# A change to a kernel

A Trainium2 kernel in raw Bass. Each change is traced through the code before it is run; then its result is given, and at the end why.

## The inputs

From the reference program:

~~~python
D_MODEL = 1024
BATCH = 1
SEQ = 1024
DEPTH = 1
NORM_EPS = 1e-6
GLA_HEADS = 4
GLA_DV = D_MODEL // GLA_HEADS
GLA_DK = GLA_DV // 2
GLA_QK = GLA_HEADS * GLA_DK
GLA_GATE_RANK = 16
GLA_GATE_NORM = 16.0
GLA_CHUNK = 16
MLSTM_HEADS = 4
MLSTM_DV = D_MODEL // MLSTM_HEADS
MLSTM_DK = MLSTM_DV // 2
MLSTM_QK = MLSTM_HEADS * MLSTM_DK
MLSTM_CHUNK = 64
MLSTM_GATE_CAP = 15.0
MLSTM_M_INIT = -1e30
GDN_HEADS = 8
GDN_DK = D_MODEL // GDN_HEADS
GDN_DV = D_MODEL // GDN_HEADS
GDN_QKV = GDN_HEADS * (2 * GDN_DK + GDN_DV)
GDN_CONV = 4
GDN_CHUNK = 64
N_BRANCHES = 3
D_FF = ((8 * D_MODEL + 3 * 256 - 1) // (3 * 256)) * 256
IN_SIZES = (GLA_QK, GLA_QK, D_MODEL, D_MODEL, GLA_GATE_RANK,
            MLSTM_QK, MLSTM_QK, D_MODEL, D_MODEL, MLSTM_HEADS, MLSTM_HEADS,
            GDN_QKV, D_MODEL, GDN_HEADS, GDN_HEADS,
            N_BRANCHES * D_MODEL)
D_IN = sum(IN_SIZES)
kernel_name = 'hybrid_gla_mlstm_gdn_adaln_block'
_drawn_inputs = setup_inputs
def setup_inputs(seed: int = 0) -> dict:
    key = jax.random.key(seed)
    ks = jax.random.split(key, 24)
    f32 = jnp.float32
    L = DEPTH
    def nrm(k, shape, scale):
        return jax.random.normal(k, shape, f32) * scale
    dt = jnp.exp(jax.random.uniform(ks[15], (L, GDN_HEADS), f32, math.log(1e-3), math.log(0.1)))
    return {
        'x': nrm(ks[0], (BATCH, SEQ, D_MODEL), 1.0),
        'c': nrm(ks[1], (BATCH, D_MODEL), 1.0),
        'ada_w': nrm(ks[2], (L, D_MODEL, 6 * D_MODEL), 0.5 * D_MODEL ** -0.5),
        'ada_b': nrm(ks[3], (L, 6 * D_MODEL), 0.02),
        'norm_mix': 1.0 + nrm(ks[4], (L, D_MODEL), 0.05),
        'norm_ffn': 1.0 + nrm(ks[5], (L, D_MODEL), 0.05),
        'w_in': nrm(ks[6], (L, D_MODEL, D_IN), D_MODEL ** -0.5),
        'gla_w_g2': nrm(ks[7], (L, GLA_GATE_RANK, GLA_QK), GLA_GATE_RANK ** -0.5),
        'gla_b_g2': nrm(ks[8], (L, GLA_QK), 0.1),
        'gla_norm': 1.0 + nrm(ks[9], (L, GLA_DV), 0.05),
        'ml_i_bias': nrm(ks[10], (L, MLSTM_HEADS), 0.1),
        'ml_f_bias': jnp.linspace(3.0, 6.0, MLSTM_HEADS, dtype=f32) + nrm(ks[11], (L, MLSTM_HEADS), 0.1),
        'ml_norm': 1.0 + nrm(ks[12], (L, MLSTM_DV), 0.05),
        'gdn_conv': nrm(ks[13], (L, GDN_CONV, GDN_QKV), GDN_CONV ** -0.5),
        'gdn_a_log': jnp.log(jax.random.uniform(ks[14], (L, GDN_HEADS), f32, 1.0, 16.0)),
        'gdn_dt_bias': dt + jnp.log(-jnp.expm1(-dt)),
        'gdn_norm': 1.0 + nrm(ks[16], (L, GDN_DV), 0.05),
        'w_out': nrm(ks[17], (L, D_MODEL, D_MODEL), D_MODEL ** -0.5),
        'w_ffn_up': nrm(ks[18], (L, D_MODEL, 2 * D_FF), D_MODEL ** -0.5),
        'w_ffn_down': nrm(ks[19], (L, D_FF, D_MODEL), D_FF ** -0.5),
        'norm_final': 1.0 + nrm(ks[20], (D_MODEL,), 0.05),
    }
def setup_inputs(seed=0):
    import zlib
    import numpy as np
    out = dict(_drawn_inputs(seed))
    spreads = {}
    factors = {'norm_mix': 3.428,
     'norm_ffn': 3.828,
     'gla_w_g2': 3.17,
     'gla_b_g2': 8.0,
     'gla_norm': 8.0,
     'ml_i_bias': 64.0,
     'ml_norm': 47.427,
     'gdn_norm': 8.0}
    for name, (base, spread) in spreads.items():
        noise = np.random.default_rng([zlib.crc32(name.encode()), seed]).standard_normal(out[name].shape)
        drawn = base * np.exp(spread * noise) if base else spread * noise
        out[name] = jnp.asarray(drawn.astype(out[name].dtype))
    for name, factor in factors.items():
        out[name] = (out[name] * factor).astype(out[name].dtype)
    return out
~~~

## The kernel

This version passes the check below. Parts that the changes do not touch are left out, as marked.

~~~python
import math
from contextlib import ExitStack
import concourse.bass as bass
from concourse import mybir
F32 = mybir.dt.float32
F32R = mybir.dt.float32r
ALU = mybir.AluOpType
ACT = mybir.ActivationFunctionType
ds = bass.ds
P = 128
D = 1024
S = 1024
EPS = 1e-6
KT = D // P
NT = S // P
GLA_H, GLA_DK, GLA_DV, GLA_RANK, GLA_GATE_NORM, SUB = 4, 128, 256, 16, 16.0, 16
ML_H, ML_DK, ML_DV, ML_CAP, ML_M_INIT = 4, 128, 256, 15.0, -1e30
GDN_H, GDN_DK, GDN_DV, GDN_TAPS = 8, 128, 128, 4
# ... lines 19 to 21 left out
_SIZES = [512, 512, D, D, GLA_RANK, 512, 512, D, D, ML_H, ML_H, 3 * D, D, GDN_H, GDN_H, 3 * D]
_NAMES = ["gla_q", "gla_k", "gla_v", "gla_r", "gla_glr", "ml_q", "ml_k", "ml_v", "ml_o", "ml_i", "ml_f",
          "gdn_qkv", "gdn_z", "gdn_a", "gdn_b", "merge"]
COL = {n: sum(_SIZES[:i]) for i, n in enumerate(_NAMES)}
D_IN = sum(_SIZES)
SMALL = GLA_RANK + 2 * ML_H + 2 * GDN_H
LEVELS = [2, 4, 8, 16, 32, 64]
HALF = S // 2
MAX_SEMS = 150
class Count:
    def __init__(self, sem, step=1):
        self.sem, self.step, self.n = sem, step, 0
# ... lines 34 to 36 left out
    def wait(self, eng):
        if self.n:
            eng.wait_ge(self.sem, self.n)
# ... lines 40 to 47 left out
def _build(ctx, nc, x, c, ada_w, ada_b, norm_mix, norm_ffn, w_in, gla_w_g2, gla_b_g2, gla_norm,
           ml_i_bias, ml_f_bias, ml_norm, gdn_conv, gdn_a_log, gdn_dt_bias, gdn_norm,
           w_out, w_ffn_up, w_ffn_down, norm_final, out):
    def sb(name, shape, dt=F32, stack=ctx):
        at_byte[name] = (nc.sbuf_base + 31) // 32 * 32
        return stack.enter_context(nc.sbuf_tensor(name, shape, dt))
# ... lines 54 to 57 left out
    def sem(name):
        if name in cleared:
            sems[name] = cleared.pop(name)
        elif name not in sems:
            spare = len(sems) + len(cleared) < MAX_SEMS
            sems[name] = ctx.enter_context(nc.semaphore(name)) if spare else cleared.pop(next(iter(cleared)))
        return sems[name]
    def end_section():
# ... lines 66 to 68 left out
        for n in nums[1:] + [None]:
            if n != prev + 1 if n is not None else True:
# ... lines 71 to 76 left out
    banks = [ctx.enter_context(nc.psum_tensor(f"bank{i}", [P, 512], F32)) for i in range(8)]
    ident = sb("ident", [P, P])
    tri = sb("tri", [P, P])
    ones = sb("ones", [P, P])
    eps = sb("eps", [P, 1])
    ln_dk = sb("ln_dk", [P, 1])
    last_row = sb("last_row", [P, P])
    neg_mask = sb("neg_mask", [P, 2, P])
# ... lines 85 to 91 stand in the diff
    conv_col = sb("conv_col", [P, GDN_TAPS * 24])
    w_raw = sb("w_raw", [P, 2, KT, P])
    inproj = ExitStack()
    A_W, B_W = ([sb(f"w{n}_{h}", [P, KT, 256], F32R) for h in ("hi", "lo")] for n in "AB")
    gdn_g = sb("gdn_g", [P, 4, NT, GDN_H], stack=inproj)
    ml_g = sb("ml_g", [P, 6, NT, ML_H], stack=inproj)
    glr_t = sb("glr_t", [GLA_RANK, S], stack=inproj)
    w_v = w_in.rearrange("(k p) n -> p k n", p=P)
    def load_half(sp, i, src):
        sp.dma_start(w_raw[:, i, :, 0:src.shape[2]], src).then_inc(sem(f"w_in{i}"), 16)
    def qk_cols(q0, k0):
        return [w_v[:, :, ds(q0, P)], w_v[:, :, ds(k0, P)]]
    def split(pool, i, buf, width, own):
        hi, lo = (w[:, :, i * width:(i + 1) * width] for w in buf)
        raw = w_raw[:, i, :, 0:width]
# ... lines 107 to 111 left out
    def token_major(bank, t, buf, n0, n1, steps, n_out=0):
# ... lines 113 to 117 left out
    def feature_major(bank, half, buf, n0, steps, n=P):
# ... lines 119 to 136 left out
    qg = part_of(rows_region, 0, S)
    kg = part_of(rows_region, 1024, S)
    vg = part_of(rows_region, 2048, NT, GLA_DV + 1)
    mg = part_of(rows_region, 4104, NT, GLA_DV)
    kt_sub = part_of(rows_region, 6152, 2, NT, P)
    kq = part_of(feat_region, 0, 2, S)
    v_t = part_of(feat_region, 2048, S)
    gdn_m = part_of(feat_region, 3072, NT, GDN_DV)
    la = part_of(feat_region, 4096, S)
    pm = part_of(feat_region, 5120, len(LEVELS), 2, P)
    pair_buf = part_of(feat_region, 6656, 20 * P)
    conv_in = mb("conv_in", [P, 2, S + GDN_TAPS - 1])
# ... lines 149 to 155 left out
    gain_g = mb("gain_g", [P, GLA_DV])
# ... lines 157 to 168 left out
    ybuf = mb("ybuf", [P, 2, 256])
    rs = mb("rs", [P, 4])
    w_g2 = mb("w_g2", [GLA_RANK, P])
    b_g2 = mb("b_g2", [P, GLA_H])
# ... lines 173 to 182 left out
    state_g = mb("state_g", [P, GLA_DV + 1])
    mh = mb("mh", [P, 6, NT])
    gabs = kt_sub[:, 1, 0:2].rearrange("p i n -> p (i n)")
    x_rows = part_of(rows_region, 0, NT, D)
    x_t = part_of(feat_region, 0, KT, S)
    t_ring = part_of(rows_region, 4104, 4, 512)
    sq_out = conv_in[:, 0, 3:3 + D]
    VEC = 48 + 3 * KT
    vec_rows = conv_in[0:VEC, 1, 8:8 + P]
    conv_rows = conv_in[0:GDN_TAPS * 24, 1, 136:136 + P]
    small_raw = conv_in[:, 1, 264:264 + KT * SMALL].rearrange("p (k n) -> p k n", k=KT)
# ... lines 194 to 202 left out
    pf = rows_region[0:SMALL, 0:S]
    rows = rows_region[0:ML_H, 1024:1024 + 3 * S].rearrange("p (a s) -> p a s", a=3)
# ... lines 205 to 221 left out
    G = banks[0:2]
    M = banks[2:8]
    class Steps:
        def __init__(self, eng, own):
            self.eng, self.own, self.counts = eng, own, {}
        def __call__(self, ins, name=None):
            n = self.counts.setdefault(name or self.own, Count(sem(name or self.own)))
            n.inc(ins)
            n.wait(self.eng)
        def free_bank(self, ins, u):
            ins.then_inc(sem(f"proj_read{u % 2}"), 1)
            self.eng.wait_ge(sem(f"proj_read{u % 2}"), u // 2 + 1)
    def gla_cols(br, f):
        q, k, v, r = (COL[n] for n in (("gla_q", "gla_k", "gla_v", "gla_r") if br == "gla" else
                                       ("ml_q", "ml_k", "ml_v", "ml_o")))
        g = COL["merge"] + (0 if br == "gla" else D)
        return [qk_cols(f * P + q, f * P + k)] + \
            [qk_cols(f * 256 + v, f * 256 + (v + P))] + \
            [qk_cols(f * 256 + (r + o), f * 256 + (g + o)) for o in (0, P)]
    def gdn_cols(h):
        o = COL["gdn_qkv"]
        return [qk_cols(h * P + o, h * P + (o + D)),
# ... lines 244 to 266 stand in the diff
        for half in range(2):
            nc.scalar.activation(h_hi[:, k, half * HALF:(half + 1) * HALF], banks[half][:], ACT.Copy) \
                .then_inc(sem("gather_hi"), 1)
    def gather_lo(dve, n, k):
        for half in range(2):
            cols = slice(half * HALF, (half + 1) * HALF)
            dve.wait_ge(sem("gather_hi"), 2 * n + half + 1)
            dve.tensor_tensor(h_lo[:, k, cols], banks[half][:], h_hi[:, k, cols].bitcast(F32), ALU.subtract) \
                .then_inc(sem("gather_lo"), 1)
# ... lines 276 to 283 stand in the diff
    W_EARLY_AT = [2 + 8 * m for m in range(W_EARLY)]
    ADA_W, ADA_SLOTS = 256, 4
    ada_ring = [over(f"ada_{n}", [P, KT, ADA_W], F32, at_byte[f"w{n}"]) for n in ("A_hi", "A_lo", "B_hi", "B_lo")]
    ada_v = ada_w.rearrange("(k p) n -> p k n", p=P)
    ADA = [(part, j) for j in range(D // ADA_W) for part in (0, 1)]
# ... lines 289 to 292 left out
    def constants_pool(pool):
# ... lines 294 to 300 left out
        fill(ident[:], 0.0)
        made.wait(pool)
        select(ident[:], [[-1, P]], 0, 1, ALU.not_equal, 1.0)
# ... lines 304 to 322 left out
    def ada_load(sp, m):
# ... lines 324 to 326 left out
        o = part * D + j * ADA_W
        sp.dma_start(ada_ring[m % ADA_SLOTS][:], ada_v[:, :, o:o + ADA_W]).then_inc(sem(f"ada_in{m % ADA_SLOTS}"), 16)
    def ada_pe(pe, m):
        slot, bank = m % ADA_SLOTS, banks[6 + m % 2]
# ... lines 331 to 338 left out
    def ada_dve(dve, step, m):
        part, j = ADA[m]
        bank = banks[6 + m % 2]
# ... lines 342 to 344 left out
        if part == 0:
            step(dve.tensor_tensor(mod_col[:, 1, cols], bank[:, 0:n], ada_b_col[:, 0, cols], ALU.add), "ada_out")
        else:
            dst = mod_col[:, 0, cols]
            step(dve.scalar_tensor_tensor(dst, bank[:, 0:n], 1.0, ada_b_col[:, 1, cols], ALU.add, ALU.add), "ada_out")
            step(dve.tensor_tensor(dst, dst, gain_col[:, 0, cols], ALU.mult))
    def prologue_sp(sp):
# ... lines 352 to 368 left out
        for i in range(GLA_H):
            sp.dma_start(b_g2[:, i:i + 1], gla_b_g2.rearrange("(n a) -> n a", a=1)[i * P:i * P + P, :]) \
                .then_inc(sem("gain_in"), 16)
    def prologue_pe(pe):
        pe.wait_ge(sem("const_made"), IDENT_MADE)
        pe.wait_ge(sem("vec_in"), 80)
        nc.tensor.transpose(banks[5][:, 0:VEC], vec_rows, ident[0:VEC, 0:VEC]).then_inc(sem("cols_up"), 1)
        nc.tensor.transpose(banks[4][:, 0:GDN_TAPS * 24], conv_rows, ident[0:96, 0:96]).then_inc(sem("cols_up"), 1)
        for g in range(2 * KT):
            half, k = divmod(g, KT)
# ... lines 379 to 381 left out
            for j in range(4):
                tp = nc.tensor.transpose(banks[g % 4][:, j * P:j * P + P], x_rows[:, 4 * half + j, k * P:k * P + P],
                                         ident[:])
            tp.then_inc(sem("xt_up"), 1)
# ... lines 386 to 389 left out
    def x_evict(eng, step, g):
        half, k = divmod(g, KT)
        eng.wait_ge(sem("xt_up"), g + 1)
        dst = x_t[:, k, half * HALF:(half + 1) * HALF]
        if g % 2 == 0:
            step(nc.scalar.activation(dst, banks[g % 4][:], ACT.Copy), "xt_act")
        else:
            step(eng.tensor_copy(dst, banks[g % 4][:]), "xt_dve")
    def prologue_act(act, step):
        A = nc.scalar.activation
        def x_norm(t):
            act.wait_ge(sem(f"rows_in{t}"), 16)
            step(A(sq_out, x_rows[:, t], ACT.Square, accum_out=ss_x[:, t:t + 1]))
            step(A(ss_x[:, t:t + 1], ss_x[:, t:t + 1], ACT.Ln, scale=1.0 / D, bias=eps[:]))
            step(A(rstd_x[:, t:t + 1], ss_x[:, t:t + 1], ACT.Exp, scale=-0.5), "x_rstd")
        act.wait_ge(sem("cols_up"), 2)
        step(A(vec_col, banks[5][:, 0:VEC], ACT.Copy))
        step(A(conv_col[:], banks[4][:, 0:GDN_TAPS * 24], ACT.Copy))
        step(A(c_sig, c_col, ACT.Exp, scale=-1.0), "c_exp")
# ... lines 409 to 425 left out
    def prologue_dve(dve, step):
# ... lines 427 to 429 left out
        def low(n):
            k, half = 2 * (n // 4) + n % 2, n // 2 % 2
            cols = slice(half * HALF, (half + 1) * HALF)
            dve.wait_ge(sem("h_hi"), n + 1)
            step(dve.tensor_tensor(h_lo[:, k, cols], t_ring[:, n % 4], h_hi[:, k, cols].bitcast(F32), ALU.subtract),
# ... lines 435 to 440 stand in the diff
        step(dve.tensor_tensor(c_act[:], c_col, c_sig, ALU.mult), "c_act")
        step(dve.tensor_copy(mod_col[:, 3], ada_b_col[:, 3]))
        step(dve.tensor_scalar(mod_col[:, 2], ada_b_col[:, 4], 1.0, None, ALU.add))
# ... lines 444 to 452 left out
        for n in range(2 * KT):
            j, q = divmod(n, 4)
# ... lines 455 to 460 left out
            step(dve.tensor_scalar(t_ring[:, n % 4], x_t[:, k, half * HALF:(half + 1) * HALF], mod_col[:, 0, k:k + 1],
                                   mod_col[:, 1, k:k + 1], ALU.mult, ALU.add), "h_full")
# ... lines 463 to 469 left out
    ROW_BANKS = ((M[3], M[4]), (M[5], M[0]))
# ... lines 471 to 475 left out
    def lead_pe(pe, b):
        if b == 11:
            pe.wait_ge(sem("pf"), 2)
            for t in range(NT):
                tp = nc.tensor.transpose(M[0][:, t * SMALL:(t + 1) * SMALL], pf[:, t * P:t * P + P],
                                         ident[0:SMALL, 0:SMALL])
            tp.then_inc(sem("lead_pe"), 1)
        elif b == 22:
# ... lines 484 to 486 left out
            for q in range(2):
                for t in range(NT):
                    src = logs_m[:, t] if q == 0 else capped[:, t, 0:ML_H]
                    tp = nc.tensor.transpose(ROW_BANKS[q][t // 4][0:ML_H, t % 4 * P:t % 4 * P + P], src, ident[:])
            tp.then_inc(sem("lead_pe"), 1)
        elif b == 28:
            pe.wait_ge(sem("lead_dve"), LEAD_DVE["m_row"])
            for t in range(NT):
                tp = nc.tensor.transpose(M[1][:, t * ML_H:(t + 1) * ML_H], rows[:, 2, t * P:t * P + P],
                                         ident[0:ML_H, 0:ML_H])
            tp.then_inc(sem("lead_pe"), 1)
# ... lines 498 to 526 left out
    def lead_dve(dve, step, b):
        tt = dve.tensor_tensor
        if b == 12:
# ... lines 530 to 532 left out
            step(tt(capped, pg[:, :, 16:24], over_tiles(gb[:, 0:8]), ALU.add), "lead_dve")
# ... lines 534 to 609 left out
        return sum(mod_part(n)[2] for n in range(i))
# ... lines 611 to 651 left out
    N_IT = GDN_H
    B1, B2, PAIR, CHUNK2, TAIL = 80, 42, 20, 5, 50
    LB = 52
    BEATS = LB + N_IT * (B1 + B2) - B2 + TAIL
    def p1(i):
        return LB + i * (B1 + B2)
    def p2(i):
        return p1(i) + B1
    def branch(i):
        return "gla" if i < GLA_H else "ml"
    groups, units, spans = [], [], []
    def add_group(halves, width, kind, n, i, r=0):
# ... lines 664 to 676 left out
        for cols, (kind, n, r) in zip(gla_cols(branch(i), i % 4), (("qk", 4, 0), ("v", NT, 0), ("rg", NT, 0),
                                                                 ("rg", NT, 1))):
# ... lines 679 to 682 left out
    N_UNITS = len(units)
# ... lines 684 to 709 left out
    def fill_unit(pe, u, s0, s1):
        g, kind, n, _, _ = units[u]
        if s0 == 0:
            if kind != "small" and first_unit[g] == u:
                pe.wait_ge(sem("w_lo"), 4 * (g + 1))
            if u >= 2:
                pe.wait_ge(sem(f"proj_read{u % 2}"), u // 2)
# ... lines 717 to 727 left out
        if kind in WIDE:
# ... lines 729 to 733 left out
    def act_unit(act, step, u):
        _, kind, n, i, r = units[u]
# ... lines 736 to 743 left out
        elif kind == "qk":
            if i:
                act.wait_ge(sem("g_y"), NT * i)
# ... lines 747 to 754 left out
        elif kind == "zg":
            if i >= 0:
                act.wait_ge(sem("g_y"), NT * i + n + 1)
# ... lines 758 to 760 left out
            act.wait_ge(sem("sig_used"), m - 2)
            if n == 0 and r == 0:
                act.wait_ge(sem("sig_used"), m)
# ... lines 764 to 769 left out
            act.wait_ge(sem("sig_used"), m - 2)
        step(nc.scalar.activation(sig[:, m % 3], mg[:, t], ACT.Exp, scale=-1.0), "zg_exp")
    def dve_unit(dve, step, u, stage):
        _, kind, n, i, r = units[u]
# ... lines 774 to 780 left out
        if stage == 0:
            if kind == "zg":
                dve.wait_ge(sem("zg_exp"), NT * (i + 1) + n + 1)
            else:
                dve.wait_ge(sem(f"proj_read{u % 2}"), u // 2 + 1)
# ... lines 786 to 795 left out
    def finish_factor(eng, m, factor, base, ex):
        eng.wait_ge(sem("sig_recip"), m + 1)
        eng.tensor_tensor(factor, base, ex, ALU.mult).then_inc(sem("sig_used"), 1)
        eng.wait_ge(sem("sig_used"), m + 1)
# ... lines 800 to 815 left out
        step(dve.tensor_tensor(lo, raw, hi.bitcast(F32), ALU.subtract), "w_lo")
# ... lines 817 to 821 left out
    def gdn_front_pe(pe, i, d, part):
# ... lines 823 to 836 left out
        elif part == 1:
            if d == 0:
                pe.wait_ge(sem("gate_pre"), i + 1)
                if i > GLA_H:
                    pe.wait_ge(sem("ml_eq"), NT * (i - GLA_H))
                    pe.wait_ge(sem("ml_w"), NT * (i - GLA_H))
# ... lines 843 to 863 left out
    def gdn_front_dve(dve, step, i, d):
        dve.wait_ge(sem("gdn_row"), PAIRS * i + d + 1)
        step(dve.tensor_tensor(wts[:].rearrange("p c (q t) -> p c q t", q=2),
                               M[1][:].rearrange("p (c q t) -> p c q t", c=2, q=2),
                               neg_mask[:].unsqueeze(1).broadcast_to([P, 2, 2, P]), ALU.add), "gdn_w")
# ... lines 869 to 873 left out
    def gdn_pe(pe, i, d, j):
# ... lines 875 to 879 left out
        if j == 1:
            pe.wait_ge(sem("gdn_xt"), 7 * D_ + 1)
            if d == 0 and i:
                pe.wait_ge(sem("g_y"), NT * i)
            for c in range(2):
                last = nc.tensor.transpose(M[3][:, c * P:c * P + P], xmt[:, c], ident[:])
# ... lines 886 to 904 left out
        elif j >= 14:
            c, s = divmod(j - 14, 3)
            t = 2 * d + c
            T = NT * i + t
            if s == 0:
# ... lines 910 to 912 left out
                mm(M[4][:, 0:P], kq[:, 0, t * P:t * P + P], state_d[:], start=True, stop=True) \
# ... lines 914 to 918 left out
            else:
                if T:
                    pe.wait_ge(sem("gdn_y"), T)
# ... lines 922 to 926 left out
    def gdn_act(act, step, i, d, j):
# ... lines 928 to 944 left out
        elif j >= 14:
            c, s = divmod(j - 14, 3)
# ... lines 947 to 950 left out
            elif s == 2:
                act.wait_ge(sem("gdn_os"), T + 1)
                if T:
                    act.wait_ge(sem("gdn_y"), T)
                if T % NT == 0 and i:
                    act.wait_ge(sem("g_y"), NT * i)
# ... lines 957 to 965 stand in the diff
        dve.wait_ge(sem("gdn_e"), D_ + 1)
        dve.wait_ge(sem("gdn_kq"), D_ + 1)
        if D_:
# ... lines 969 to 972 left out
        step(dve.tensor_tensor(xmt[:], xmt[:], ident[:].unsqueeze(1).broadcast_to([P, 2, P]), ALU.add), "gdn_xt")
    def gdn_out_dve(dve, step, i, t):
        T = NT * i + t
        dve.wait_ge(sem("gdn_rms"), T + 1)
        dve.wait_ge(sem("sig_used"), gate_no[GDN[i - 1] + 6 + t] + 1)
        y_free(dve, 2 * NT * i + t)
        step(dve.scalar_tensor_tensor(ybuf[:, t % 2, 0:P], M[5][:, 0:P], rs[:, 2:3], gdn_m[:, t], ALU.mult, ALU.mult),
             "gdn_y")
    def gdn_dve(dve, step, i, d, j):
# ... lines 982 to 999 left out
        elif j == 1:
# ... lines 1001 to 1003 left out
            step(tt(qdec[:], qdec[:], kq[:, 1, 2 * d * P:2 * (d + 1) * P].rearrange("p (c t) -> p c t", c=2),
# ... lines 1005 to 1020 left out
        elif j >= 14:
            c, s = divmod(j - 14, 3)
            t = 2 * d + c
            T = NT * i + t
            if s == 0:
                dve.wait_ge(sem("gdn_ks"), T + 1)
                dve.wait_ge(sem("gdn_kv"), D_ + 1)
                step(stt(rhs[:], M[4][:, 0:P], gq[:, 3, t:t + 1], vbeta[:, c], ALU.mult, ALU.add), "gdn_r")
            elif s == 2:
                dve.wait_ge(sem("gdn_os"), T + 1)
                step(stt(state_d[:], state_d[:], gex[:, 2, t:t + 1], M[4][:, 2 * P:3 * P], ALU.mult, ALU.add),
# ... lines 1032 to 1034 left out
    def head_pe(pe, i, r):
        if branch(i) == "gla" and r in HEAD_AT:
            n = HEAD_AT.index(r)
            if n == 0:
                pe.wait_ge(sem("g2_in"), 16 * (i + 1))
                for u in range(2):
                    pe.wait_ge(sem(f"proj_read{u}"), 1)
# ... lines 1042 to 1112 left out
    def prep_pool(pool, step, i, c):
        C = NT * i + c
        cs = slice(c * P, c * P + P)
        if c == 0:
            u = QK[i]
            for n in (2, 3):
                pool.wait_ge(sem(f"proj_read{(u + n) % 2}"), (u + n) // 2 + 1)
# ... lines 1120 to 1129 left out
    def ml_prep_pe(pe, i, c):
        C = NT * (i - GLA_H) + c
        if c == 0:
            pe.wait_ge(sem("ml_mh"), i - GLA_H + 1)
# ... lines 1134 to 1145 left out
    def ml_prep_dve(dve, step, i, c, stage):
# ... lines 1147 to 1150 left out
        else:
            dve.wait_ge(sem("ml_eq"), C - ML_C0 + 1)
            if c == 0:
                for n in (0, 1):
                    dve.wait_ge(sem(f"proj_read{(QK[i] + n) % 2}"), (QK[i] + n) // 2 + 1)
            step(dve.tensor_tensor(qd[:, C % 3], qg[:, c * P:c * P + P], qd[:, C % 3], ALU.mult), "ml_qd")
    def chunk_pe(pe, i, c, stage):
# ... lines 1158 to 1161 left out
        if stage == 0:
# ... lines 1163 to 1169 left out
            if br == "gla":
# ... lines 1171 to 1177 left out
                nc.tensor.transpose(M[2][:, 0:P], ke[:, c % 2], ident[:]).then_inc(sem("g_sc"), 1)
            else:
                mm(M[0][:, 0:P], kg[:, cs], qg[:, cs], start=True, stop=True)
                nc.tensor.transpose(M[2][:, 0:P], kg[:, cs], ident[:]).then_inc(sem("g_sc"), 1)
        else:
            pe.wait_ge(sem("g_scd"), C + 1)
            pe.wait_ge(sem("g_s"), C + i + 1)
            if C:
                pe.wait_ge(sem("g_y"), C)
# ... lines 1187 to 1194 left out
    def chunk_act(act, step, i, c, stage):
# ... lines 1196 to 1205 left out
        else:
            act.wait_ge(sem("g_os"), C + 1)
            if C:
                act.wait_ge(sem("g_y"), C)
            if c == 0:
                act.wait_ge(sem("gdn_y"), NT * (i + 1))
# ... lines 1212 to 1275 left out
    def conv_act(act, step, i, r):
        A = nc.scalar.activation
        for j in range(3):
            o = r - CONV_AT[i][j]
            e = conv_in[:, j % 2, GDN_TAPS - 1:]
            if o == 0:
# ... lines 1282 to 1287 left out
                act.wait_ge(sem(f"proj_read{(GDN[i] + 2 * j + 1) % 2}"), (GDN[i] + 2 * j + 1) // 2 + 1)
                step(A(conv_acc[:], conv_in[:, j % 2, 0:S], ACT.Copy, scale=conv_w[:, 0, j:j + 1]), "conv_tap")
# ... lines 1290 to 1298 left out
            elif o == 8 and j < 2:
                act.wait_ge(sem("conv_silu"), 2 * (i + 1) + j + 1)
                step(A((conv_acc[:], e)[j], (kq[:, 1], kq[:, 0])[j], ACT.Square), "conv_sq")
    def conv_pe(pe, i, r):
        for j in range(2):
            if r == CONV_AT[i][j] + 11:
                pe.wait_ge(sem("conv_sq"), 2 * (i + 1) + j + 1)
                if j == 0 and i >= 0:
                    pe.wait_ge(sem("gdn_y"), NT * (i + 1))
                for t in range(NT):
                    sq = (conv_acc, conv_in[:, 1, GDN_TAPS - 1:])[j]
# ... lines 1310 to 1320 left out
    def gates_dve(dve, step, i, r):
# ... lines 1322 to 1326 left out
        if r == GATES_AT[i] + 1:
# ... lines 1328 to 1332 left out
            step(stt(gq[:, 1], lnss[:, 0], -0.5, gh[:, 0], ALU.mult, ALU.add))
            step(dve.tensor_scalar(gq[:, 1], gq[:, 1], LN_DK, None, ALU.add))
            step(stt(gex[:, 0], lnss[:, 1], -0.5, gh[:, 0], ALU.mult, ALU.add))
            step(tt(gq[:, 0], gex[:, 0], gh[:, 1], ALU.add))
            step(tt(gex[:, 1], gh[:, 3], gq[:, 2], ALU.add))
# ... lines 1338 to 1341 left out
    after = {g: unit_done[u] + 1 for g, u in last_unit.items()}
    split_at = {}
    for g in range(len(groups)):
# ... lines 1345 to 1348 left out
    for b, gs in split_at.items():
        for g, h in gs:
            if g + 1 < len(groups):
# ... lines 1352 to 1356 left out
    def place(b):
        if b < LB:
            return -1, None, b - (LB - B2)
        i, r = divmod(b - LB, B1 + B2)
        if i == N_IT:
            i, r = N_IT - 1, r + B1 + B2
        return (i, r, None) if r < B1 else (i, None, r - B1)
    def chunk_at(b, offset):
        for i in range(N_IT):
            c, s = divmod(b - p2(i) - offset, CHUNK2)
# ... lines 1367 to 1372 stand in the diff
        @block.sync
        def _(sp):
            prologue_sp(sp)
            for b in range(BEATS + 1):
                i, r1, r2 = place(b)
                if r1 is not None:
                    mod_sp(sp, i, r1)
                if r1 == 0 and branch(i) == "gla":
                    if i:
                        sp.wait_ge(sem("gla_g"), 4 * i)
                    sp.dma_start(w_g2[:], gla_w_g2[:, i * P:i * P + P]).then_inc(sem("g2_in"), 16)
                if b == p1(GLA_H) + 35:
# ... lines 1385 to 1397 stand in the diff
                    if m == 0:
                        sp.wait_ge(sem("sig_used"), N_GATES)
                        sp.wait_ge(sem("gates_out"), 32)
# ... lines 1401 to 1403 left out
                    else:
                        sp.wait_ge(sem("out_split"), m)
                    sp.dma_start(w_raw[:, 1], out_v[:, :, m * P:m * P + P]).then_inc(sem("out_in"), 16)
# ... lines 1407 to 1438 stand in the diff
                if b - p2(N_IT - 1) in W_EARLY_AT:
                    m = W_EARLY_AT.index(b - p2(N_IT - 1))
                    if m == 0:
                        pool.wait_ge(sem("proj0"), N_UNITS // 2)
                        pool.wait_ge(sem("proj1"), N_UNITS // 2)
# ... lines 1444 to 1447 left out
                    step(pool.tensor_tensor(w_raw[:, 1], w_raw[:, 1], gate, ALU.mult))
                    step(pool.tensor_copy(hi, w_raw[:, 1]))
                    step(pool.tensor_tensor(lo, w_raw[:, 1], hi.bitcast(F32), ALU.subtract), "out_split")
        @block.tensor
        def _(pe):
            prologue_pe(pe)
            for b in range(BEATS):
                i, r1, r2 = place(b)
                if i < 0:
                    lead_pe(pe, b)
                if r1 is not None:
                    gdn_pe(pe, i, *divmod(r1, PAIR))
                    head_pe(pe, i, r1)
                    mod_pe(pe, i, r1)
                for offset, stage in ((SCORES, 0), (OUTPUT, 1)):
                    at_ = chunk_at(b, offset)
                    if at_:
                        chunk_pe(pe, *at_, stage)
                at_ = chunk_at(b, ML_PREP_PE)
                if at_ and branch(at_[0]) == "ml":
                    ml_prep_pe(pe, *at_)
                if r2 is not None and i < N_IT - 1:
                    conv_pe(pe, i, r2)
                    if r2 >= B2 - 4 and r2 < B2 - 1:
                        gdn_front_pe(pe, i + 1, 0, r2 - (B2 - 4))
                elif r2 is not None and r2 in EARLY_AT:
                    gather_pe(pe, EARLY_AT.index(r2), early_parts)
                for u, s0, s1 in fill[b]:
                    fill_unit(pe, u, s0, s1)
        @block.scalar
        def _(act):
            step = Steps(act, "act_step")
            nc.scalar.preload_act_table_set("natural_log_exp_and_others")
            prologue_act(act, step)
            for b in range(BEATS):
                i, r1, r2 = place(b)
# ... lines 1484 to 1487 left out
                if r2 is not None:
                    for u in units_at.get(b - 1, ()):
                        act_unit(act, step, u)
                if r1 is not None:
                    gdn_act(act, step, i, *divmod(r1, PAIR))
                    head_act(act, step, i, r1)
                for offset, stage in ((SCORES, 0), (OUTPUT, 1)):
                    at_ = chunk_at(b, offset)
                    if at_:
                        chunk_act(act, step, *at_, stage)
                at_ = chunk_at(b, ML_PREP_ACT)
                if at_ and branch(at_[0]) == "ml":
                    ml_prep_act(act, step, *at_)
                for stage in range(2):
                    at_ = chunk_at(b, PREP_ACT + stage)
                    if at_ and branch(at_[0]) == "gla":
                        prep_act(act, step, *at_, stage)
                for g, h in split_at.get(b, ()):
                    split_hi(act, step, g, h)
                if r2 is not None and i < N_IT - 1:
                    conv_act(act, step, i, r2)
                    gates_act(act, step, i, r2)
                    if r2 == B2 - 1:
                        gdn_front_act(act, step, i + 1, 0)
                elif r2 is not None and r2 in EARLY_AT:
                    n = EARLY_AT.index(r2)
                    if n == 0:
                        act.wait_ge(sem("proj0"), N_UNITS // 2)
                        act.wait_ge(sem("proj1"), N_UNITS // 2)
                    gather_hi(act, n, n)
                if r1 is not None:
                    for u in units_at.get(b - 1, ()):
                        act_unit(act, step, u)
                    if r1 in ZG_AT:
                        zg_act(act, step, i, ZG_AT.index(r1))
        @block.vector
        def _(dve):
            step = Steps(dve, "dve_step")
            prologue_dve(dve, step)
            for b in range(BEATS):
                i, r1, r2 = place(b)
# ... lines 1529 to 1532 left out
                if r1 is not None:
                    gdn_dve(dve, step, i, *divmod(r1, PAIR))
                    head_dve(dve, step, i, r1)
                    mod_dve(dve, step, i, r1)
                if r2 == 0 and i >= 0:
                    gdn_out_dve(dve, step, i, NT - 1)
                for offset, stage in ((SCORES, 0), (OUTPUT, 1), (OUTPUT + 2, 2)):
                    at_ = chunk_at(b, offset)
                    if at_:
                        chunk_dve(dve, step, *at_, stage)
                at_ = chunk_at(b, PREP_DVE)
                if at_ and branch(at_[0]) == "gla":
                    prep_dve(dve, step, *at_)
                for stage in range(2):
                    at_ = chunk_at(b, ML_PREP_DVE[stage])
                    if at_ and branch(at_[0]) == "ml":
                        ml_prep_dve(dve, step, *at_, stage)
                if r2 is not None and i < N_IT - 1:
                    gates_dve(dve, step, i, r2)
                    conv_dve(dve, step, i, r2)
                    if r2 == B2 - 2:
                        gdn_front_dve(dve, step, i + 1, 0)
                    if r2 == B2 - 1:
# ... lines 1556 to 1563 stand in the diff
                    for u in units_at.get(b - 2 - stage, ()):
                        if units[u][1] == "rg":
                            dve_unit(dve, step, u, stage)
                    if r1 is not None and r1 - 1 - stage in ZG_AT:
                        dve_unit(dve, step, GDN[i - 1] + 6 + ZG_AT.index(r1 - 1 - stage), stage)
# ... lines 1569 to 1572 left out
    mixers.close()
    inproj.close()
    x1 = sb("x1", [P, NT, D])
    gates = sb("gates", [P, 2, D])
# ... lines 1577 to 1583 stand in the diff
    rstd = sb("rstd", [P, NT], stack=out_proj)
    up_v = w_ffn_up.rearrange("(k p) n -> p k n", p=P)
    down_v = w_ffn_down.rearrange("(k p) n -> p k n", p=P)
    F_STEPS = D_FF // (2 * P)
    N_OUT = 2 * (D // 256)
# ... lines 1589 to 1591 left out
    OUT_BANKS, UP_BANKS = banks[0:6], banks[6:8]
    def tile_done(t):
        return NT + 3 * (t + 1)
    with nc.Block() as block:
        @block.sync
        def _(sp):
            for i in range(2):
                sp.dma_start(gates[:, i], gates_dram[i].partition_broadcast(P)).then_inc(sem("gates_in"), 16)
            for n in range(KT - EARLY):
                gather_sp(sp, n, EARLY + n, late_parts)
            for m in range(W_EARLY, N_OUT):
# ... lines 1603 to 1605 left out
                sp.dma_start(w_raw[:, i], out_v[:, :, m * P:m * P + P]).then_inc(sem(f"w_in{i}"), 16)
# ... lines 1607 to 1619 left out
        def _(pe):
            for n in range(KT - EARLY):
                gather_pe(pe, n, late_parts)
            pe.wait_ge(sem("gather_lo"), 2 * (KT - EARLY))
            def norm_up(t):
                for q in range(2):
# ... lines 1626 to 1628 left out
                    for j in range(4):
                        tp = nc.tensor.transpose(UP_BANKS[q][:, j * P:j * P + P],
                                                 normed[:, t % 2, (4 * q + j) * P:(4 * q + j + 1) * P], ident[:])
                    tp.then_inc(sem("norm_up"), 1)
# ... lines 1633 to 1642 left out
        def _(act):
# ... lines 1644 to 1647 left out
            for m in range(W_EARLY, N_OUT):
                act.wait_ge(sem("out_gated"), m + 1 - W_EARLY)
                i = m % 2
                nc.scalar.activation(O_W[m // 2][0][:, :, i * P:i * P + P], w_raw[:, i], ACT.Copy) \
                    .then_inc(sem("out_hi"), 1)
            for t in range(NT):
# ... lines 1654 to 1656 left out
                own.inc(nc.scalar.activation(ss[:, t:t + 1], ss[:, t:t + 1], ACT.Ln, scale=1.0 / D, bias=eps[:]))
                own.wait(act)
                nc.scalar.activation(rstd[:, t:t + 1], ss[:, t:t + 1], ACT.Exp, scale=-0.5).then_inc(sem("rstd"), 1)
                for q in range(2):
                    act.wait_ge(sem("full"), 2 * t + q + 1)
                    nc.scalar.activation(h_hi[:, 4 * q:4 * q + 4, t * P:t * P + P], full[:, q], ACT.Copy) \
                        .then_inc(sem("norm_hi"), 1)
# ... lines 1664 to 1670 stand in the diff
                i = m % 2
                dve.wait_ge(sem(f"w_in{i}"), 16 * ((m - W_EARLY) // 2 + 1))
                gate = gates[:, 0, m * P:m * P + P].unsqueeze(1).broadcast_to([P, KT, P])
                dve.tensor_tensor(w_raw[:, i], w_raw[:, i], gate, ALU.mult).then_inc(sem("out_gated"), 1)
                dve.wait_ge(sem("out_hi"), m + 1 - W_EARLY)
                hi, lo = (w[:, :, i * P:i * P + P] for w in O_W[m // 2])
                dve.tensor_tensor(lo, w_raw[:, i], hi.bitcast(F32), ALU.subtract).then_inc(sem("out_split"), 1)
# ... lines 1678 to 1684 left out
            def norm_split(t):
                for q in range(2):
# ... lines 1687 to 1693 left out
                    dve.tensor_tensor(full[:, q], full[:, q], shift, ALU.add).then_inc(sem("full"), 1)
# ... lines 1695 to 1699 left out
            for n, (t, g) in enumerate(order):
                cols = slice(g * 256, g * 256 + 256)
                dve.wait_ge(sem("proj"), n + 1)
                dve.tensor_tensor(x1[:, t, cols], x1[:, t, cols], OUT_BANKS[n % 6][:, 0:256], ALU.add) \
# ... lines 1704 to 1714 left out
    D_W = [sb(f"wD_{h}", [P, 2, D], F32R) for h in ("hi", "lo")]
    hid = [sb(f"hid_{h}", [P, 2, S], F32R) for h in ("hi", "lo")]
    e_buf = sb("e_buf", [P, 2, HALF])
    fin_gain = sb("fin_gain", [P, D])
    f_ss = sb("f_ss", [P, NT])
    f_junk = sb("f_junk", [P, D])
    f_rstd = sb("f_rstd", [P, NT])
    UP, DOWN = banks[0:4], banks[4:8]
    GROUPS = 3 * F_STEPS - 1
    def group_halves(g):
        i, n = divmod(g, 3)
# ... lines 1726 to 1728 left out
    with nc.Block() as block:
        @block.sync
        def _(sp):
            for g in range(GROUPS):
                for j, src in enumerate(group_halves(g)):
                    if g:
                        sp.wait_ge(sem("w_split"), 4 * (g - 1) + 2 * (j + 1))
                    if g % 3 == 1:
                        sp.dma_start(w_raw[:, j].rearrange("p k n -> p (k n)"), src).then_inc(sem(f"w_in{j}"), 16)
# ... lines 1738 to 1745 left out
        def _(pool):
            own, gated = Count(sem("w_split")), Count(sem("w_gated"))
            for g in range(GROUPS):
                i, n = divmod(g, 3)
# ... lines 1750 to 1755 left out
                for j in range(2):
                    pool.wait_ge(sem(f"w_in{j}"), 16 * (g + 1))
                    if n == 1:
                        raw = w_raw[:, j].rearrange("p k n -> p (k n)")
# ... lines 1760 to 1818 left out
        def _(dve):
# ... lines 1820 to 1826 left out
            for i in range(F_STEPS):
# ... lines 1828 to 1845 left out
                for n in range(2 * NT):
# ... lines 1847 to 1851 left out
                    dve.tensor_tensor(acc, acc, DOWN[n % 4][:], ALU.add).then_inc(sem("down_read"), 1)
# ... lines 1853 to 1879 left out
~~~

## The check

Each version is built for the chip and then run in the instruction-level simulator with its race detector on. The run must end, and the outputs must be finite and agree with the reference within bounds. A version can fail by a data race, a semaphore race, a deadlock, NaN or inf, wrong values, a read of memory that it has not written, or a refusal by the build. The simulator fills memory that was never written with NaN and refuses most reads of bytes that still belong to an earlier tile. The race detector takes semaphore waits and drains, with what follows from them, as order. Queue order serves between TensorE's matmuls and transposes, except in the row-tile case below; on another engine it does not order a compute instruction's write after an earlier compute instruction's read, whatever the distance. It also counts as data races, when nothing orders them, two engines on one PSUM bank and 32-partition quadrant, reads included; two matmuls from different row tiles of one tiling mode into one bank and quadrant; and two Pool instructions in which different Q7 cores both read or both write the same 16 partitions, the cores being counted from each operand's start partition. A wait on an engine's compute instruction covers its earlier compute instructions. Most reads of SBUF or PSUM bytes last written under another tensor's name are refused, padding included.

## Change 1, to the kernel above

~~~diff
--- before.py
+++ after.py
@@ -85,7 +85,7 @@
     level_mask = sb("level_mask", [P, len(LEVELS), 64])
     pair_mask = sb("pair_mask", [P, P])
     gates_dram = nc.dram_tensor("gates_scratch", (2, D), F32, kind="Internal").ap()
-    y_dram = nc.dram_tensor("y_scratch", (3, S, D), F32, kind="Internal").ap()
+    y_dram = nc.dram_tensor("y_scratch", (S, D), F32, kind="Internal").ap()
     h_hi = sb("h_hi", [P, KT, S], F32R)
     h_lo = sb("h_lo", [P, KT, S], F32R)
     mod_col = sb("mod_col", [P, 4, KT])
@@ -244,23 +244,16 @@
                 [w_v[:, :, ds(h * P + (o + 2 * D + i), 64)] for i in (0, 64)],
                 qk_cols(h * P + COL["gdn_z"], h * P + (COL["merge"] + 2 * D))]
     def gather_sp(sp, n, k, parts):
-        if n >= 2:
-            sp.wait_ge(sem("gather_up"), n - 1)
-        for b in range(3):
-            sp.dma_start(parts[n % 2][b], y_dram[b, :, k * P:k * P + P].rearrange("(t p) n -> p t n", p=P)) \
-                .then_inc(sem(f"gather_in{n % 2}"), 16)
-    def gather_sum(dve, n, parts):
-        a, b, c = parts[n % 2]
-        dve.wait_ge(sem(f"gather_in{n % 2}"), 48 * (n // 2 + 1))
-        dve.tensor_tensor(a, a, b, ALU.add).then_inc(sem("gather_two"), 1)
-        dve.wait_ge(sem("gather_two"), n + 1)
-        dve.tensor_tensor(a, a, c, ALU.add).then_inc(sem("gather_sum"), 1)
+        if n >= len(parts):
+            sp.wait_ge(sem("gather_up"), n - len(parts) + 1)
+        sp.dma_start(parts[n % len(parts)], y_dram[:, k * P:k * P + P].rearrange("(t p) n -> p t n", p=P)) \
+            .then_inc(sem(f"gather_in{n % len(parts)}"), 16)
     def gather_pe(pe, n, parts):
-        pe.wait_ge(sem("gather_sum"), n + 1)
+        pe.wait_ge(sem(f"gather_in{n % len(parts)}"), 16 * (n // len(parts) + 1))
         if n:
             pe.wait_ge(sem("gather_lo"), 2 * n)
         for t in range(NT):
-            tp = nc.tensor.transpose(banks[t // 4][:, t % 4 * P:t % 4 * P + P], parts[n % 2][0][:, t], ident[:])
+            tp = nc.tensor.transpose(banks[t // 4][:, t % 4 * P:t % 4 * P + P], parts[n % len(parts)][:, t], ident[:])
         tp.then_inc(sem("gather_up"), 1)
     def gather_hi(act, n, k):
         act.wait_ge(sem("gather_up"), n + 1)
@@ -276,8 +269,7 @@
     def by_tile(ap):
         return ap.rearrange("p (t n) -> p t n", n=P)
     EARLY = 6
-    early_parts = [(by_tile(conv_in[:, 0, 0:S]), by_tile(conv_in[:, 1, 0:S]), w_raw[:, 0]),
-                   (by_tile(kq[:, 0]), by_tile(kq[:, 1]), by_tile(v_t[:]))]
+    early_parts = [by_tile(conv_in[:, 0, 0:S]), by_tile(conv_in[:, 1, 0:S]), by_tile(la)]
     EARLY_AT = [3 + 7 * n for n in range(EARLY)]
     out_v = w_out.rearrange("(k p) n -> p k n", p=P)
     W_EARLY = 4
@@ -435,6 +427,7 @@
                  "h_lo")
         step(dve.memset(conv_in[:, :, 0:GDN_TAPS - 1], 0.0))
         step(dve.memset(cum_0[:], 0.0))
+        step(dve.memset(ybuf[:], 0.0))
         dve.wait_ge(sem("c_exp"), 1)
         step(dve.tensor_scalar(c_sig, c_sig, 1.0, None, ALU.add))
         step(dve.reciprocal(c_sig, c_sig))
@@ -957,9 +950,22 @@
                 step(A(junk[:, 0:P], M[5][:, 0:P], ACT.Square, accum_out=rs[:, 0:1]))
                 step(A(rs[:, 1:2], rs[:, 0:1], ACT.Ln, scale=1.0 / GDN_DV, bias=eps[:]))
                 step(A(rs[:, 2:3], rs[:, 1:2], ACT.Exp, scale=-0.5), "gdn_rms")
+    def stores(n):
+        heads, rest = divmod(n // 2, NT)
+        stored = sum(4 * (i == 0) + 4 * (1 <= i < GLA_H) for i in range(heads))
+        if heads == 0:
+            stored += min(rest, 4)
+        elif heads < GLA_H:
+            stored += max(rest - 4, 0)
+        return stored, n // 2 - stored
+    def stores_landed(eng, n):
+        stored, added = stores(n)
+        if stored:
+            eng.wait_ge(sem(f"y_out{n % 2}"), 16 * stored)
+        if added:
+            eng.wait_ge(sem(f"y_add{n % 2}"), 16 * added)
     def y_free(dve, n):
-        if n >= 2:
-            dve.wait_ge(sem(f"y_out{n % 2}"), 16 * (n // 2))
+        stores_landed(dve, n)
     def gdn_solve_dve(dve, step, i, d):
         D_ = PAIRS * i + d
         xmt = xmt2[d % 2]
@@ -1367,6 +1373,14 @@
             if s == 0 and 0 <= c < NT:
                 return i, c
         return None
+    def gdn_store_at(b):
+        i, r1, r2 = place(b)
+        if r2 == 1 and i >= 0:
+            return i, NT - 1
+        for t in range(NT - 1):
+            if r1 == PAIR * (t // 2) + 18 + 3 * (t % 2):
+                return i, t
+        return None
     PREP_DVE, PREP_ACT, PREP_POOL, SCORES, OUTPUT = -8, -7, -5, 1, 4
     ML_PREP_PE, ML_PREP_DVE, ML_PREP_ACT = -5, (-4, -2), -3
     with nc.Block() as block:
@@ -1385,13 +1399,10 @@
                     sp.wait_ge(sem("sig_used"), ML_GATE0)
                     sp.dma_start(gain_g[:], ml_norm.partition_broadcast(P)).then_inc(sem("ml_gain"), 16)
                 for n in range(EARLY):
-                    if b == (p2(N_IT - 1) + EARLY_AT[n] - 12 if n > 1 else p1(N_IT - 1) + 50 + 31 * n):
+                    if b == p1(N_IT - 1) + 40 if n < 3 else b == p2(N_IT - 1) + EARLY_AT[n - 3] + 2:
                         if n == 0:
-                            sp.wait_ge(sem("w_lo"), 4 * len(groups))
                             for q in range(2):
-                                sp.wait_ge(sem(f"y_out{q}"), 16 * NT * (N_IT - 1))
-                        if n == 1:
-                            sp.wait_ge(sem("gdn_y"), NT * N_IT)
+                                stores_landed(sp, 2 * NT * (N_IT - 1) + q)
                         gather_sp(sp, n, n, early_parts)
                 if b - p2(N_IT - 1) in W_EARLY_AT:
                     m = W_EARLY_AT.index(b - p2(N_IT - 1))
@@ -1407,32 +1418,38 @@
                 for g, h in load_at.get(b, ()):
                     sp.wait_ge(sem("w_lo"), 4 * (g - 1) + 2 * (h + 1))
                     load_half(sp, h, groups[g][0][h])
-                if r1 is not None:
-                    for t in range(NT):
-                        if r1 == PAIR * (t // 2) + 18 + 3 * (t % 2) and t < NT - 1:
-                            sp.wait_ge(sem("gdn_y"), NT * i + t + 1)
-                            sp.dma_start(y_dram[2, t * P:t * P + P, i * P:i * P + P], ybuf[:, t % 2, 0:P]) \
-                                .then_inc(sem(f"y_out{t % 2}"), 16)
-                if r2 == 1 and i >= 0:
-                    t = NT - 1
+                at_ = gdn_store_at(b)
+                if at_ and at_[0] == 0:
+                    i, t = at_
                     sp.wait_ge(sem("gdn_y"), NT * i + t + 1)
-                    sp.dma_start(y_dram[2, t * P:t * P + P, i * P:i * P + P], ybuf[:, t % 2, 0:P]) \
-                        .then_inc(sem(f"y_out{t % 2}"), 16)
+                    sp.dma_start(y_dram[t * P:t * P + P, 0:GLA_DV], ybuf[:, t % 2]).then_inc(sem(f"y_out{t % 2}"), 16)
                 at_ = chunk_at(b, OUTPUT + 3)
-                if at_:
+                if at_ and 1 <= at_[0] < GLA_H:
                     i, t = at_
-                    f = i % 4
                     sp.wait_ge(sem("g_y"), NT * i + t + 1)
-                    sp.dma_start(y_dram[i // GLA_H, t * P:t * P + P, f * GLA_DV:(f + 1) * GLA_DV], ybuf[:, t % 2]) \
+                    sp.dma_start(y_dram[t * P:t * P + P, i * GLA_DV:(i + 1) * GLA_DV], ybuf[:, t % 2]) \
                         .then_inc(sem(f"y_out{t % 2}"), 16)
             for q in range(2):
-                sp.wait_ge(sem(f"y_out{q}"), 16 * NT * N_IT)
+                stores_landed(sp, 2 * NT * N_IT + q)
             sp.wait_ge(sem("gates_out"), 64)
         @block.gpsimd
         def _(pool):
             constants_pool(pool)
             step = Steps(pool, "pool_step")
-            for b in range(BEATS):
+            for b in range(BEATS + 1):
+                at_ = gdn_store_at(b)
+                if at_ and at_[0]:
+                    i, t = at_
+                    pool.wait_ge(sem("gdn_y"), NT * i + t + 1)
+                    pool.dma_start(y_dram[t * P:t * P + P, i * P:i * P + P], ybuf[:, t % 2, 0:P],
+                                   accum_op=ALU.add).then_inc(sem(f"y_add{t % 2}"), 16)
+                at_ = chunk_at(b, OUTPUT + 3)
+                if at_ and not 1 <= at_[0] < GLA_H:
+                    i, t = at_
+                    f = i % 4
+                    pool.wait_ge(sem("g_y"), NT * i + t + 1)
+                    pool.dma_start(y_dram[t * P:t * P + P, f * GLA_DV:(f + 1) * GLA_DV], ybuf[:, t % 2],
+                                   accum_op=ALU.add).then_inc(sem(f"y_add{t % 2}"), 16)
                 at_ = chunk_at(b, PREP_POOL)
                 if at_ and branch(at_[0]) == "gla":
                     prep_pool(pool, step, *at_)
@@ -1556,8 +1573,6 @@
                         gdn_solve_dve(dve, step, i + 1, 0)
                 elif r2 is not None:
                     for n, e_at in enumerate(EARLY_AT):
-                        if r2 == e_at - 1:
-                            gather_sum(dve, n, early_parts)
                         if r2 == e_at + 2:
                             gather_lo(dve, n, n)
                 for stage in range(3):
@@ -1577,7 +1592,7 @@
     out_proj = ExitStack()
     O_W = [A_W, B_W] + [[sb(f"w{n}_{h}", [P, KT, 256], F32R, stack=out_proj) for h in ("hi", "lo")] for n in "EF"]
     y_parts = sb("y_parts", [P, 2, 3, S], stack=out_proj)
-    late_parts = [[by_tile(y_parts[:, n, b]) for b in range(3)] for n in range(2)]
+    late_parts = [by_tile(y_parts[:, n, 0]) for n in range(2)]
     normed, sq = y_parts[:, 0, 0:2], y_parts[:, 0, 2]
     full = y_parts[:, 1, 0].rearrange("p (q k n) -> p q k n", q=2, n=P)
     ss = sb("ss", [P, NT], stack=out_proj)
@@ -1664,7 +1679,6 @@
         @block.vector
         def _(dve):
             for m in range(KT - EARLY):
-                gather_sum(dve, m, late_parts)
                 gather_lo(dve, m, EARLY + m)
             dve.wait_ge(sem("gates_in"), 32)
             for m in range(W_EARLY, N_OUT):
~~~

### Trace

1. The diff, hunk by hunk.
 - `y_dram` shrinks from (3, S, D) to (S, D).
 - `gather_sp` issues one DMA per k, `gather_sum` goes, and `gather_pe` waits on `gather_in{n % len(parts)}`.
 - `early_parts` becomes three buffers: `conv_in` 0, `conv_in` 1, `la`.
 - The prologue gains a memset of `ybuf`.
 - `stores`, `stores_landed` and `y_free` count `y_out{q}` and `y_add{q}`.
 - `gdn_store_at` is new. Early gathers move to `p1(7)+40` and to p2(7) beats 5, 12, 19; the `w_lo` and `gdn_y` waits go.
 - Sync stores only GDN head 0 and GLA heads 1 to 3. Pool issues the rest with `accum_op=ALU.add`, and its loop gains a beat.
 - The DVE `gather_sum` calls go, and `late_parts` is two single buffers.

2. Is every column plainly stored before anything adds to it? GDN 0 stores columns 0:256, with 128:256 coming from the other half of `ybuf`. GLA 0 and GDN 1 then add there. GLA 1 stores 256:512 in p2(1); GDN 2 and 3 add in p1(2) and p1(3). GLA 2 stores 512:768; GDN 4 and 5 come later. GLA 3 stores 768:1024; GDN 6 and 7 come later. ML 4 to 7 add last. No add meets unwritten DRAM.

3. Is the extra half of `ybuf` zero when GDN 0 stores it? The new `memset(ybuf[:], 0.0)` is on DVE, and Sync waits `gdn_y`, a later DVE instruction, which covers it. GDN writes only `0:P`. The first GLA write comes at p2(0)+6, after GDN 0's tile 7 in DVE order. In slot 0 it is n=8: `divmod(4,8)` gives stored 4, added 0, so it waits `y_out0 >= 64`. Chunk 1, n=9, waits `y_out1 >= 64`. The zeros are read before GLA replaces them.

4. Counts of `stores(n)`.
 - n=2: stored 1, added 0.
 - n=10: n//2=5, stored 4, added 1.
 - n=16: stored 4, added 4.
 - n=24 (head 1, chunk 0): n//2=12, stored 4, added 8; GLA 0 gave 4 adds and GDN 1 gave 4, correct.
 - n=26: stored 5, added 8, correct.
 - n=64: stored 16, added 16.
 - n=112: stored 16, added 40.
 - n=128: stored 16, added 48, in all 64 = NT*N_IT/2*2 per slot, which matches the old final `16 * NT * N_IT`.

5. Can two accumulates, or a store and an accumulate, touch the same DRAM rows unordered? The Trainium skill's DMA page warns that an accumulate reads and later writes, so an earlier DMA's semaphore must be waited on. Row tile t always leaves from slot `t % 2`, for GDN and GLA alike. The DVE write of n waits for all n//2 earlier DMAs of that slot, then increments `gdn_y` or `g_y`, and the issuer waits on that. Example: GDN 1 tile 0 has DVE wait `y_out0 >= 64`, `y_add0 >= 64`, then `gdn_y` 9, then the Pool DMA. Same-row DMAs are thus serial.

6. Semaphore races on `y_add{q}`: at most one DMA per slot semaphore is in flight, because the next one follows the DVE wait. Sync's wait for 640 at `p1(7)+40` can be met only by the first 40, as add 41 is issued after DVE saw 640. The same holds for `y_out{q}`, whose increments all come from Sync. These close.

7. Legality of the adds. The DMA page ties accumulate to the Pool queue. Source and destination are both fp32, with no PSUM and no cast. Each destination names every element once.

8. Deadlock. `gdn_out_dve` for t=7 is at r2=0 and its DMA at r2=1; `g_y` comes at OUTPUT+2 and its DMA at OUTPUT+3. So Pool at beat b waits for DVE of beat b-1. DVE reuses a slot two chunks (10 beats) later. In p2(7), Pool at r2=2 waits for `out_in`, and Sync for `sig_used >= N_GATES`. DVE first needs an add issued after that at chunk 2, r2=16, for chunk 0's add at r2=7. The old Sync had the same block ahead of its r2=7 store, with the same deadline, and the printed Pool waits (`proj0`, `proj1`) are for PE work finished earlier. The wait lines at 1444 to 1447 are left out.

9. `gdn_store_at` edges: for b < LB, `place` gives i=-1 and r1 None, hence None. For b=BEATS, `place` gives (7, None, 50), nothing. The last chunk add is at p2(7)+42, inside the range.

10. Early gathers. The conditional parses as `(b == p1+40) if n < 3 else (...)`. Columns 0:768 for k=0..5 need GDN 0 to 5, GLA 0 to 2 and ML 4 to 6, all of i <= 6. `stores_landed(sp, 112+q)` waits for all of i <= 6. GDN 7 and ML 7 touch columns 896:1024 and 768:1024, disjoint from them. k=6, 7 stay for the late gather, after the final `stores_landed(sp, 128+q)`.

11. Are the destinations free at `p1(7)+40`? `conv_act` and `conv_dve` run only for `i < N_IT - 1`, so the last `conv_in` work is in p2(6). The landed adds of ML 6 chunks 6 and 7 follow DVE writes at p2(6)+36 and +41, so they cover DVE up to there. The exact beat of the last v convolution read (`CONV_AT`) is left out. `la` holds GLA data by its printed use area; its readers are left out, and no printed ML line uses it.

12. Reuse: n=3 at r2=5 waits `gather_up >= 1`, the transposes of r2=3; n=5 at r2=19 waits for 3. PE n=3 waits `gather_in0 >= 32`. The second DMA on each semaphore follows the first through PE. These close.

13. `gather_pe(0)` formerly waited on DVE's `gather_sum`, which also covered readers of banks 0 and 1. Now it waits on a DMA issued at `p1(7)+40`. Does anything else keep the r2=3 transposes behind the last unit's eviction? PE waits `gdn_y >= 63` in d=3, a DVE instruction near r1=77, and DVE waits `proj_read` in unit stage 0. ML preparation and scores waits follow near p2(7), their lines partly left out. The beat of the last unit is left out too. This order is plausible, not shown.

14. `w_raw[:, 1]` is reloaded at r2=2 without the removed `w_lo` wait. `sig_used >= N_GATES` remains. The last gates come from ML 7's `rg` units, whose PE work waits `w_lo >= 4*(g+1)`; that orders the load after the last split.

15. Late gathers: `parts[n % 2][:, t]` fits the new list. `normed` and `full` overwrite `y_parts` after `gather_lo`, which follows `gather_hi` and `gather_up`. Semaphore names: +3, -2, so one more against 150; the total cannot be formed.

16. Weighing: numbering, accumulation order and coverage all close. The riskiest access is the accumulating DMA on shared rows, closed by `stores_landed` in `y_free`. What remains is step 13, with step 11 behind it, both possible data races only if the unseen schedule is unkind. The forecast is a pass.

Verdict before the run: it passes the check (chance of passing: 71 in 100).

### Result

The version failed with a data race.

~~~text
PsumBankConflict: PSUM bank conflict (core 0): PE WRITE(bank0) and the earlier Activation READ(bank0) both use PSUM bank 0, partitions 0-31, and nothing orders them: the earlier instruction is Activation instruction #1811 and engine PE is only synchronized with Activation instructions through #1810.
Prior Instruction I-19837 : ACT Activation wait:S[sig_used]>=188 out=[dt.float32@sig_set+256:[[768, 128], [1, 256]]] in=[dt.float32@bank0_set:[[512, 128], [1, 256]], 0, -1, 0] func=ActivationFunctionType.Exp  update:S[proj_read0]++1
Current Instruction I-14230 :  PE Matmult wait:S[gather_in0]>=16 out=[dt.float32@bank0_set:[[512, 128], [1, 128]]] in=[dt.float32@ident_set:[[128, 128], [1, 128]], dt.float32@conv_in_set:[[2054, 128], [1, 128]]] start_tensor_calc=True stop_tensor_calc=True is_transpose=True tile_size=(128, 128) tile_position=(0, 0) 
~~~

## Trying a fix

Step 13 found it: the PE transpose, held only by `gather_in0` at 16, writes bank 0 while ACT instruction #1811, the Exp that raises `proj_read0`, is covered only through #1810. The first early gather must wait for the last evictions of both banks.

~~~diff
--- before.py
+++ after.py
@@ -1489,4 +1489,7 @@
                         gdn_front_pe(pe, i + 1, 0, r2 - (B2 - 4))
                 elif r2 is not None and r2 in EARLY_AT:
+                    if r2 == EARLY_AT[0]:
+                        for q in range(2):
+                            pe.wait_ge(sem(f"proj_read{q}"), (N_UNITS + 1 - q) // 2)
                     gather_pe(pe, EARLY_AT.index(r2), early_parts)
                 for u, s0, s1 in fill[b]:
~~~

Each unit raises `proj_read{u % 2}` once, so the totals are `(N_UNITS + 1) // 2` and `N_UNITS // 2`, and waiting for both orders every eviction before the transposes. The old `gather_sum` at r2=2 likely already followed them, so a deadlock is improbable. Late gathers lie in a new block and need no such wait. Hidden faults, such as a late reader of `la`, remain the main risk. Chance of passing: 84 in 100.

The patched version passed the check.

The run confirms that waiting for both `proj_read` totals closes the reported conflict and brings no deadlock; the patched version was not run on a chip. The patch cures the fault and keeps the whole change. It gives up only a start of the first early transposes ahead of the last evictions. That each unit raises its semaphore once rests partly on left-out lines, though `fill_unit` counts that way. The bank 1 wait was not tested alone.

## Why change 1 failed

The deciding rule is in the check: two engines on one PSUM bank and quadrant need an order, reads included. The Trainium skill's PSUM page says that overlapping accesses raise `PSUM_COLLISION` with wrong reads. A transpose that lands first also destroys the projection result, so a chip is exposed too. Before the change the order likely ran through the Vector engine, where `dve_unit` waited for the evictions ahead of the removed `gather_sum`.

The trace in hindsight. Step 13 found the exact place and asked the right question. It then ended on "This order is plausible, not shown", and step 16 forecast a pass.

Its substitutes do not reach the read. `gdn_y >= 63` belongs to r1 near 77 and is tied to no final `proj_read`. "DVE waits `proj_read` in unit stage 0" helps only if PE afterwards waits on the Vector engine, and the removed `gather_sum` was that wait.

The printed code held a sign. `gather_hi` on the scalar queue is preceded at n=0 by waits on `proj0` and `proj1` at `N_UNITS // 2`, so the end of projection is not taken for granted at this beat. Those semaphores are not the eviction counts. The `y_add` counts recount correctly. The patch does not touch what step 11 left open, and the run of the patched version reports no race there.

To carry over. When a change removes or replaces a wait, list every other engine's PSUM accesses, reads and writes, that the old wait covered. Then find what else orders the last user of each bank and quadrant before its next access by a different engine.
